# A change to a kernel

A Trainium2 kernel in Tile. Each change is traced through the code before it is run; then its result is given, and at the end why.

## The inputs

From the reference program:

~~~python
D_MODEL = 1024
BATCH = 1
SEQ = 256
DEPTH = 2
HEAD_DIM = 64
MIX_WIDTH = D_MODEL
A_HEADS = MIX_WIDTH // 2 // HEAD_DIM
A_PATTERNS = ((128, 1), (512, 4), (2048, 16))
B_HEADS = MIX_WIDTH // 2 // (2 * HEAD_DIM)
C_HEADS = MIX_WIDTH // HEAD_DIM
C_KV_HEADS = C_HEADS // 4
C_HALF_WINDOW = 128
Q_BLOCK = 128
A_WIDTH = A_HEADS * HEAD_DIM
B_QK_WIDTH = B_HEADS * 2 * HEAD_DIM
B_V_WIDTH = B_HEADS * 2 * HEAD_DIM
EVEN_IN = 3 * A_WIDTH + 2 * B_QK_WIDTH + B_V_WIDTH + MIX_WIDTH
C_KV_WIDTH = C_KV_HEADS * HEAD_DIM
ODD_IN = MIX_WIDTH + 2 * C_KV_WIDTH + MIX_WIDTH
EPS = 1e-6
NEG_INF = -1e30
N_HEADS = 4
MIX_WIDTH_2 = N_HEADS * HEAD_DIM
N_BRANCH = 4
NORM_EPS = 1e-6
MASK_VALUE = -1e30
SB_QBLOCK = 128
RWKV_DECAY_LORA = 64
RWKV_AAA_LORA = 64
RWKV_MV_LORA = 32
RWKV_GATE_LORA = 128
RWKV_GN_EPS = 64e-5
MOBA_BLOCK = 256
MOBA_TOPK = 3
MOBA_QCHUNK = 32
ROPE_THETA = 500000.0
ROPE_DIM = HEAD_DIM // 4
HGRN_CHUNK = 16
D_FF = -(-(8 * D_MODEL) // (3 * 256)) * 256
def setup_inputs(seed=0):
    out = dict(first_inputs(seed))
    for name, value in second_inputs(seed + 1).items():
        if name != "x":
            out[name + "_2"] = value
    return out
def setup_inputs(seed=0):
    import zlib
    import numpy as np
    out = dict(_drawn_inputs(seed))
    spreads = {}
    factors = {'norm_g': 2.787,
     'diff_lq1': 38.607,
     'diff_lk1': 64.0,
     'diff_lq2': 8.0,
     'diff_lk2': 8.0,
     'diff_subln_g': 4.615,
     'c_sink': 3.881,
     'rwkv_a0_2': 2.696,
     'rwkv_k_k_2': 6.616,
     'rwkv_gn_w_2': 6.058,
     'rwkv_gn_b_2': 6.431,
     'rwkv_v0_2': 5.301,
     'hgrn_gn_g_2': 6.281,
     'norm2_g_2': 2.833,
     'final_g_2': 7.972}
    for name, (base, spread) in spreads.items():
        noise = np.random.default_rng([zlib.crc32(name.encode()), seed]).standard_normal(out[name].shape)
        drawn = base * np.exp(spread * noise) if base else spread * noise
        out[name] = jnp.asarray(drawn.astype(out[name].dtype))
    for name, factor in factors.items():
        out[name] = (out[name] * factor).astype(out[name].dtype)
    return out
~~~

## The kernel

This version passes the check below. Parts that the changes do not touch are left out, as marked.

~~~python
import math
from contextlib import ExitStack, contextmanager
import numpy as np
import concourse.bass as bass
import concourse.tile as tile
from concourse import mybir
from concourse._compat import with_exitstack
F32 = mybir.dt.float32
F32R = mybir.dt.float32r
U8 = mybir.dt.uint8
AF = mybir.ActivationFunctionType
OP = mybir.AluOpType
AX = mybir.AxisListType
PSUM = bass.MemoryType.PSUM
S = 256
D = 1024
DEPTH = 2
EPS = 1e-6
BIG = 1e30
KAPPA = math.exp(-0.5)
# ... lines 21 to 26 left out
ROW_OFF = {}
# ... lines 28 to 40 left out
def shape_constants():
# ... lines 42 to 48 left out
    bias = []
    for h in range(8):
        sl = 2.0 ** (-8.0 * (h + 1) / 8)
# ... lines 52 to 56 left out
    bias = np.stack([to_tiles(b) for b in bias]).astype(np.float32)
    j = np.arange(128)
    ident = np.eye(128)
# ... lines 60 to 63 left out
    halves = (j[:, None] // 64 == j[None, :] // 64) * 1.0
# ... lines 65 to 71 left out
    for lv in range(7):
        b = 2 ** lv
        up.append((j[:, None] // (2 * b) == j[None, :] // (2 * b)) & (j[:, None] // b % 2 == 0)
                  & (j[None, :] // b % 2 == 1))
    up = np.stack(up, 1)
    lo = up.transpose(2, 1, 0)
    msk = np.concatenate([up, lo], 1).astype(np.float32).reshape(128, 14 * 128)
# ... lines 79 to 100 stand in the diff
    @contextmanager
    def phase(self, **bufs):
        with ExitStack() as st:
            self.ph = {k: (st.enter_context(self.tc.tile_pool(name=k, bufs=b)), c) for k, (b, c) in bufs.items()}
            yield
    def s2(self, name="s2", dt=F32, tag="s2"):
        pool, c = self.ph[tag]
        t = pool.tile([128, c], dt, name=name, tag=tag)
        return t
    def g2(self, name="g2", dt=F32):
        t = self.p_g.tile([128, 512], dt, name=name, tag="g2")
        return t
    def par(self, name):
        t = self.p_par.tile([128, 512], F32, name=name, tag="par")
        return t
    def big(self, name):
        t = self.p_big.tile([128, D], F32, name=name, tag="big")
        return t
    def ng(self, name):
# ... lines 120 to 126 stand in the diff
        return t
    def mx(self, name="mx"):
        t = self.p_mx.tile([128, 512], F32, name=name, tag="mx")
        return t
    def pair(self, name):
        hi = self.p_act.tile([128, 8, S], F32R, name=name + "h", tag="acth")
        lo = self.p_act.tile([128, 8, S], F32R, name=name + "l", tag="actl")
        return hi, lo
    def row_bc(self, out, name, off, n):
        r = self.a["rows"]
        src = bass.AP(tensor=r.tensor, offset=r.offset + ROW_OFF[name] + off, ap=[[0, 128], [1, n]])
        self.nc.gpsimd.dma_start(out, src)
    def load_consts(self):
        nc, a = self.nc, self.a
        cp = self.p_const
        self.cols = cp.tile([128, N_COLS], F32, name="cols")
        nc.scalar.dma_start(self.cols, a["cols"])
        self.x = cp.tile([128, 2, D], F32, name="xres")
        self.cst = cp.tile([128, N_CST], F32, name="cst")
# ... lines 146 to 152 stand in the diff
            self.nc.sync.dma_start(self.x[:, t, :], self.a["x"][0, t * 128:(t + 1) * 128, :])
    def load_masks(self, after):
        self.nc.vector.tensor_copy(self.cst[:, 256:257], after[:, 0:1])
        self.nc.gpsimd.dma_start(self.cst[:, 256:], self.a["cst"][:, 256:])
        self.msk = self.p_const.tile([128, 14, 128], U8, name="msk")
        for i in range(2):
            m = self.big("mskf")[:, :896]
# ... lines 160 to 162 left out
    def lazily(self, by):
        tc = self.tc
        at = tc.cur_priority
        tc.cur_priority = at + by
        yield
        tc.cur_priority = at
# ... lines 169 to 190 stand in the diff
    def mm3(self, out, ah, al, bh, bl, start, stop, **kw):
        mm = self.nc.tensor.matmul
        mm(out, lhsT=ah, rhs=bh, start=start, stop=False, **kw)
        mm(out, lhsT=ah, rhs=bl, start=False, stop=False, **kw)
        mm(out, lhsT=al, rhs=bh, start=False, stop=stop, **kw)
    def proj_tok(self, act, w, c0, done, skew=False):
# ... lines 197 to 203 stand in the diff
            self.mm3(ps[t], hi[:, k, t * 128:(t + 1) * 128], lo[:, k, t * 128:(t + 1) * 128],
                     wb[k][0], wb[k][1], k == 0, k == 7)
            if skew and k == 7:
                done(t, ps[t])
        if k1 == 8 and not skew:
            for t in range(2):
                done(t, ps[t])
    def proj_fm(self, act, w, c0, done, cols=4, wb=None):
        self.proj_fm_part(act, w, c0, done, 0, 8, [self.mm() for _ in range(cols // 2)], cols, wb)
    def proj_fm_part(self, act, w, c0, done, k0, k1, ps, cols=4, wb=None):
        hi, lo = act
        if wb is None:
            wb = self.block(w, c0, k0, k1)
        for k in range(k0, k1):
            for i in range(cols):
                self.mm3(ps[i // 2][:, (i % 2) * 256:(i % 2) * 256 + 256], wb[k][0][:, i * 128:i * 128 + 128],
                         wb[k][1][:, i * 128:i * 128 + 128], hi[:, k, :], lo[:, k, :],
                         k == 0 and i % 2 == 0, k == 7 and i % 2 == 1, skip_group_check=True)
# ... lines 222 to 251 stand in the diff
        for g in range(0, n, 4):
            m = min(4, n - g)
            ps = self.mx("tr")
            for j in range(m):
                nc.tensor.transpose(ps[:, j * 128:(j + 1) * 128], src[:, (g + j) * 128:(g + j + 1) * 128], self.ident)
            h = hi[:, c0 + g:c0 + g + m, t * 128:(t + 1) * 128]
            l = lo[:, c0 + g:c0 + g + m, t * 128:(t + 1) * 128]
            pv = ps[:, :m * 128].rearrange("p (a b) -> p a b", a=m)
            nc.scalar.copy(h, pv)
            nc.vector.tensor_sub(l, pv, h.bitcast(F32))
    def rstd(self, ss, n, eps, m=1):
# ... lines 263 to 268 left out
    def norm_stat(self, t, junk):
        nc = self.nc
        ss = self.col(2, "ss")
        for j in range(2):
            s = slice(j * 512, j * 512 + 512)
            nc.scalar.activation(junk[:, s], self.x[:, t, s], AF.Square, scale=1.0 / 32, accum_out=ss[:, j:j + 1])
        return self.pow_half(ss[:, 0:1], ss[:, 1:2])
    def pow_half(self, a, b):
        v, r = self.col(1, "var"), self.col(1, "rstd")
        self.nc.vector.tensor_scalar(v, a, EPS, b, op0=OP.add, op1=OP.add)
        self.nc.gpsimd.tensor_tensor(r, v, self.mhalf[:, :1], op=OP.pow)
        return r
    def norm_rows(self, t, g, out, done=None):
        r = self.norm_stat(t, out)
        for j in range(2):
            s = slice(j * 512, j * 512 + 512)
            self.nc.vector.scalar_tensor_tensor(out[:, s], self.x[:, t, s], r, g[:, s], op0=OP.mult, op1=OP.mult)
            if done:
                done(j, s)
    def softmax(self, ps, qT, kT, bias, p, init=3.0e38):
        nc = self.nc
        nc.tensor.matmul(ps, lhsT=qT, rhs=kT, start=True, stop=True)
        nm = self.col(1, "nm")
        nc.vector.tensor_tensor_reduce(out=p, in0=ps, in1=bias, scale=1.0, scalar=init, op0=OP.add, op1=OP.min,
                                       accum_out=nm)
        l = self.col(1, "l")
        nc.scalar.activation(p, p, AF.Exp, bias=nm, scale=-1.0, accum_out=l)
# ... lines 296 to 298 left out
        ps = self.mx("pt")
# ... lines 300 to 308 left out
def v2(t):
    return t.rearrange("p (a b) -> p a b", a=2)
# ... lines 311 to 314 left out
class Mod:
    def __init__(self, n, l):
        self.n, self.l = n, l
        self.G = n.s2(f"G{l}", tag="mod")
        n.row_bc(self.G, "norm_g", l * D, D)
        self.shift, self.gate = n.s2(f"shift{l}", tag="mod"), n.s2(f"gate{l}", tag="mod")
    def src(self, part, half, k, m):
        w = self.n.a["ada_w"]
        ap = [[3 * D, 128], [128 * 3 * D, m], [1, 512]] if m > 1 else [[3 * D, 128], [1, 512]]
        return bass.AP(tensor=w.tensor, ap=ap,
                       offset=w.offset + self.l * D * 3 * D + k * 128 * 3 * D + part * D + half * 512)
# ... lines 326 to 331 left out
    def finish(self, part, half, ps):
        nc = self.n.nc
        s = slice(half * 512, half * 512 + 512)
        if part == 1:
            nc.vector.scalar_tensor_tensor(self.G[:, s], ps, 1.0, self.G[:, s], op0=OP.add, op1=OP.mult)
        elif part == 0:
            nc.scalar.copy(self.shift[:, s], ps)
        else:
            nc.scalar.activation(self.gate[:, s], ps, AF.Copy, scale=0.5)
# ... lines 341 to 346 left out
    def start(self, half, then=None):
        n, nc = self.n, self.n.nc
        bb = [self.row(part, half) for part in range(2)]
        ps = [n.mx("mod"), n.mx("mod")]
        acc = [n.s2("macc", tag="bias") for _ in range(2)]
# ... lines 352 to 358 left out
                    rv = v2(p.tile([128, 1024], F32, name="aw", tag=tag))
# ... lines 360 to 370 left out
        for part in (1, 0):
            nc.tensor.matmul(ps[part], lhsT=n.ones, rhs=acc[part], start=not (part and pe), stop=True)
            self.finish(part, half, ps[part])
    def part(self, part, half):
        n, nc = self.n, self.n.nc
        acc = n.s2("macc", tag="macc")
        for k in range(8):
            w = n.s2("aw", tag="aw")
# ... lines 379 to 409 stand in the diff
        if i < items:
            got.append(first(i))
        if i >= lag:
            second(i - lag, got[i - lag])
            if after:
                after(i - lag)
def pair_out(n, y, sg, col, yT, chunk):
    nc = n.nc
    for t in range(2):
        nc.vector.tensor_mul(y[:, t, :], y[:, t, :], sg[t][:, col:col + 128])
    ps = n.mx("tr")
    for t in range(2):
        nc.tensor.transpose(ps[:, t * 128:t * 128 + 128], y[:, t, :], n.ident)
# ... lines 423 to 429 stand in the diff
    fm = {}
    def fm_done(name, scale):
        def done(i, ps):
            t = n.s2(name)
            if scale is None:
                nc.scalar.copy(t, ps)
            else:
                nc.scalar.activation(t, ps, AF.Copy, scale=scale)
            fm[name, i] = v2(t)
        return done
    tok = {}
    def tok_done(name):
        def done(t, ps):
            o = n.s2(name)
            nc.scalar.copy(o, ps)
            tok[name, t] = o
        return done
    qk = [[n.mm() for _ in range(2)] for _ in range(2)]
    xn = [n.big("xn") for _ in range(2)]
    rs = []
    va = []
    for half in range(2):
# ... lines 452 to 466 left out
    def sg_done(half):
        def done(t, ps):
            o = n.g2("sg")
            silu2(n, ps, o)
            sg[half, t] = o
        return done
    yT = n.pair("yT")
    def scores_a(h):
# ... lines 475 to 477 left out
        rl = n.col(2, "rl")
# ... lines 479 to 486 left out
    def values_a(h, got):
        p, rl = got
# ... lines 489 to 493 left out
        pT = n.s2("pT", tag="pT")
# ... lines 495 to 508 left out
    lv = n.par("lv")
# ... lines 510 to 512 left out
    for i in range(2):
        nc.vector.scalar_tensor_tensor(lv[:, 256:320], lv[:, i * 128:i * 128 + 64], 1.0,
                                       lv[:, i * 128 + 64:i * 128 + 128], op0=OP.mult, op1=OP.mult,
                                       accum_out=lam[:, i:i + 1])
# ... lines 517 to 522 left out
    def scores_b(h):
# ... lines 524 to 544 left out
    def values_b(h, p):
        pT = n.s2("pT", tag="pT")
# ... lines 547 to 549 left out
        ss = n.col(2, "ss")
        for t in range(2):
            c = slice(t * 128, t * 128 + 128)
            for kc in range(2):
                nc.tensor.matmul(pv[:, c], lhsT=pT[:, kc * 256 + t * 128:kc * 256 + t * 128 + 128],
                                 rhs=tok["vb", kc][:, h * 128:h * 128 + 128], start=(kc == 0), stop=(kc == 1))
            nc.scalar.activation(y[:, t, :], pv[:, c], AF.Square, accum_out=ss[:, t:t + 1])
        r = n.rstd(ss, 128, EPS, 2)
        for t in range(2):
            nc.vector.scalar_tensor_tensor(y[:, t, :], pv[:, t * 128:t * 128 + 128], r[:, t:t + 1], sub[:, 128:256],
# ... lines 560 to 577 stand in the diff
        def done(i, ps):
            t = n.s2("q")
            nc.scalar.activation(t, ps, AF.Copy, scale=-0.125)
            fm["q", blk * 2 + i] = v2(t)
        return done
    def k_done(i, ps):
        pv = v2(ps)
        for half in range(2):
            tv = v2(n.s2("kd"))
# ... lines 587 to 590 left out
    def kv_block():
        hi, lo = act
        wb = n.block(w, 1024)
        o = n.s2("v")
        for t in range(2):
            ps = n.mm()
            for k in range(8):
                n.mm3(ps[:, 0:256], hi[:, k, t * 128:t * 128 + 128], lo[:, k, t * 128:t * 128 + 128],
                      wb[k][0][:, 256:512], wb[k][1][:, 256:512], k == 0, k == 7)
            nc.scalar.copy(o[:, t * 256:t * 256 + 256], ps[:, 0:256])
            tok[t] = o[:, t * 256:t * 256 + 256]
        n.proj_fm(act, w, 1024, k_done, cols=2, wb=wb)
    def sg_done(half):
        def done(t, ps):
            o = n.g2("sg")
# ... lines 606 to 611 stand in the diff
    nc.vector.tensor_scalar(sk[:, 16:32], sk[:, 0:16], -1.0, None, op0=OP.mult)
    yT = n.pair("yT")
    n.proj_fm(act, w, 0, q_done(0))
    n.proj_fm(act, w, 512, q_done(1))
    def scores(h):
        g = h // 4
        b = n.dma_bias(12 + h)
        sp = v2(n.mx("sc"))
        p = v2(n.s2("p", tag="p"))
# ... lines 621 to 630 left out
    yp = {}
    st = {}
    def values(h, got):
# ... lines 634 to 639 left out
        pT = n.s2("pT", tag="pT")
        n.transpose_p(p, pT, nc.scalar.copy)
        for t in range(2):
            o = pv[:, t * 128 + hh * 64:t * 128 + hh * 64 + 64]
            for kc in range(2):
                nc.tensor.matmul(o, lhsT=pT[:, kc * 256 + t * 128:kc * 256 + t * 128 + 128],
                                 rhs=tok[kc][:, g * 64:g * 64 + 64], start=(kc == 0), stop=(kc == 1))
            nc.vector.tensor_scalar(yp[h // 2][:, t, hh * 64:hh * 64 + 64], o, den[:, t:t + 1], None, op0=OP.mult)
    def gated(blk):
# ... lines 649 to 665 stand in the diff
    nc.scalar.activation(cs, c, AF.Tanh, scale=0.5)
    nc.vector.scalar_tensor_tensor(cs, cs, 1.0, c, op0=OP.add, op1=OP.mult)
    nc.vector.tensor_scalar(cs, cs, 0.5, None, op0=OP.mult)
    n.cs = cs
# ... lines 670 to 722 stand in the diff
        for g in list(live):
            if next(g, live) is live:
                live.remove(g)
def zsel(ap, b, z):
    return ap.rearrange("p (n z b) -> p n z b", z=2, b=b)[:, :, z, :]
def zsel4(ap, b, z):
    return ap.rearrange("p (g n z b) -> p g n z b", g=4, z=2, b=b)[:, :, :, z, :]
def run4(ap, b):
    return ap.rearrange("p (g n b) -> p g n b", g=4, b=b)
def mask4(n, lv, b, z):
    m = zsel(n.msk[:, lv, :], b, z)
    return bc(m.unsqueeze(1), [128, 4, 64 // b, b])
def pv_causal(n, h, pT, v, c0, pv):
    mm = n.nc.tensor.matmul
    o0, o1 = pv[:, h * 64:h * 64 + 64], pv[:, 256 + h * 64:256 + h * 64 + 64]
    mm(o0, lhsT=pT[:, 0:128], rhs=v[0][:, c0:c0 + 64], start=True, stop=True)
    mm(o1, lhsT=pT[:, 128:256], rhs=v[0][:, c0:c0 + 64], start=True, stop=False)
    mm(o1, lhsT=pT[:, 256:384], rhs=v[1][:, c0:c0 + 64], start=False, stop=True)
def stick_breaking(n, q, k, v, vo, yT, c0):
# ... lines 742 to 748 left out
        for par in range(2):
# ... lines 750 to 771 left out
    for h in range(4):
        ps = n.mx("pt")
# ... lines 774 to 776 left out
        pT = n.s2("pT", tag="tm")
# ... lines 778 to 806 left out
def moba(n, q, k, v, vo, yT, c0):
    nc = n.nc
    rl = n.col(8, "rl")
    got = {}
# ... lines 811 to 820 left out
        got[h] = p
# ... lines 822 to 824 left out
    for h in range(4):
# ... lines 826 to 829 left out
        ps = n.mx("pt")
        for j in range(3):
            nc.tensor.transpose(ps[:, j * 128:j * 128 + 128], p[:, j * 128:j * 128 + 128], n.ident)
        pT = n.s2("pT", tag="tm")
# ... lines 834 to 842 left out
def hgrn(n, l, q, f, key, it, sg, yT, c0):
    nc = n.nc
    mm = nc.tensor.matmul
# ... lines 846 to 851 left out
    qf, kf, ff = fl(q), fl(key), fl(f)
# ... lines 853 to 855 left out
    for par in range(2):
        r = slice(par * 64, par * 64 + 64)
        ps = n.mx("hs")
# ... lines 859 to 866 left out
    tot, b = ff, 1
    for lv in range(7):
        for par in range(2):
# ... lines 870 to 886 left out
        tot, b = nt, 2 * b
        yield
    scx = n.s2("scx", tag="tm")
    for par in range(2):
        r = slice(par * 64, par * 64 + 64)
        ps = n.mx("hs")
# ... lines 893 to 898 left out
        par, p = h % 2, (h // 2) * 128
        o0, o1 = po[:, h * 64:h * 64 + 64], po[:, 256 + h * 64:256 + h * 64 + 64]
        c = slice(h * 64, h * 64 + 64)
        mm(o0, lhsT=sc[par][:, p:p + 128], rhs=it[:, 0, c], start=True, stop=True)
        mm(o1, lhsT=scx[:, par * 256 + p:par * 256 + p + 128], rhs=it[:, 0, c], start=True, stop=False)
        mm(o1, lhsT=sc[par][:, 256 + p:384 + p], rhs=it[:, 1, c], start=False, stop=True)
    o = n.s2("ho", tag="tm")
    nc.scalar.copy(o, po)
    sq = n.s2("hsq", tag="tm")
    nc.scalar.activation(sq, po, AF.Square)
    yield
    ss = n.col(8, "ss")
    nc.vector.tensor_reduce(ss, sq.rearrange("p (a b) -> p a b", a=8), axis=AX.X, op=OP.add)
    r = n.rstd(ss, 64, 1e-6, 8)
# ... lines 913 to 920 stand in the diff
        self.n, self.l = n, l
        nc, a = n.nc, n.a
        self.wa = n.par("wa2")
        nc.gpsimd.dma_start(self.wa[:, 0:256], a["wa2"][l])
        nc.gpsimd.dma_start(self.wa[:, 256:512], a["rwkv_g2_2"][l])
        self.om = n.col(8, "ommu")
        mu = n.ccol("rwkv_mu_2", l * 8, 8)
        nc.vector.tensor_scalar(self.om, mu, -1.0, 1.0, op0=OP.mult, op1=OP.add)
        self.x = {}
    def shift(self, i, ps):
# ... lines 931 to 941 left out
    def run(self, yT, c0):
        n, nc, l = self.n, self.n.nc, self.l
        mm = nc.tensor.matmul
        col = lambda name, p: n.ccol(name, l * 2 + p, 1)
# ... lines 946 to 1063 left out
        for p in range(2):
            for c in range(2):
                s = slice(c * 128, c * 128 + 128)
                pc = cb[:, p * 2 + c:p * 2 + c + 1]
                nc.scalar.activation(pinv[:, p, s], cs[:, p, s], AF.Exp, bias=cb[:, 4 + p * 2 + c:5 + p * 2 + c],
                                     scale=KAPPA)
# ... lines 1070 to 1093 left out
        X, Y = {}, {}
        for c in range(2):
# ... lines 1096 to 1111 left out
            px = n.mx("px")
# ... lines 1113 to 1116 left out
        hd = lambda h: slice(h * 128, h * 128 + 128)
# ... lines 1118 to 1121 left out
        t1 = [n.s2("t1", tag="rt") for _ in range(2)]
        for c in range(2):
            nc.gpsimd.memset(t1[c], 0.0)
# ... lines 1125 to 1131 stand in the diff
                    mm(half(p1[c], h), lhsT=aT(c, h), rhs=zsel(X[c][:, hd(h)], z, 0), start=True, stop=True)
# ... lines 1133 to 1149 stand in the diff
        for c in range(2):
            pr_ = [n.mx("pr"), n.mx("pr")]
            for h in (0, 2, 1, 3):
# ... lines 1153 to 1186 left out
                if c:
                    mm(o, lhsT=ar[c][b0:b0 + 64, p * 256 + 128:p * 256 + 256], rhs=st[b0:b0 + 64, p * 64:p * 64 + 64],
                       start=False, stop=True)
# ... lines 1190 to 1196 stand in the diff
        nc.vector.tensor_reduce(mean, g8(y), axis=AX.X, op=OP.add)
        nc.vector.tensor_scalar(mean, mean, 1.0 / 64, None, op0=OP.mult)
        nc.vector.tensor_tensor(g8(y), g8(y), b8(mean), op=OP.subtract)
        sq = n.s2("ysq", tag="rt")
        nc.scalar.activation(sq, y, AF.Square)
        var = n.col(8, "var")
        nc.vector.tensor_reduce(var, g8(sq), axis=AX.X, op=OP.add)
        rs = n.rstd(var, 64, 64e-5, 8)
# ... lines 1205 to 1210 left out
        nc.vector.tensor_tensor(v2(y), v2(y), bw, op=OP.mult)
        nc.vector.tensor_tensor(v2(y), v2(y), bb, op=OP.add)
# ... lines 1213 to 1218 left out
def second_consts(n):
    nc = n.nc
    cp = n.p_const
# ... lines 1222 to 1236 left out
    nc.vector.tensor_sub(n.lb[:, 2:4], n.lb[:, 2:4], t[:, 2:4])
    nc.vector.tensor_scalar(n.omlb, n.lb, -1.0, 1.0, op0=OP.mult, op1=OP.add)
    nc.vector.tensor_scalar(n.nomlb, n.omlb, -1.0, None, op0=OP.mult)
# ... lines 1240 to 1247 stand in the diff
        vs[t] = n.s2("vs", tag="in")
        nc.scalar.copy(vs[t], ps)
    n.proj_tok(act, w, 512, v_done, skew=True)
    rw = Rwkv(n, l)
    n.proj_fm(act, w, 1536, lambda i, ps: rw.shift(2 + i, ps))
    n.proj_fm(act, w, 1024, lambda i, ps: rw.shift(i, ps))
    def others():
# ... lines 1255 to 1270 left out
        def ig_done(t, ps):
            s = slice(t * 256, t * 256 + 256)
            nc.scalar.copy(it[:, s], ps[:, 0:256])
            th = n.g2("th")[:, :256]
            nc.scalar.activation(th, ps[:, 256:512], AF.Tanh, scale=0.5)
            nc.vector.scalar_tensor_tensor(sg[:, s], th, 1.0, ps[:, 256:512], op0=OP.add, op1=OP.mult)
            nc.vector.tensor_mul(sg[:, s], sg[:, s], gg[:, 0:256])
        n.proj_tok(act, w, 3072, ig_done)
        yield
        yield from hgrn(n, l, v2(hq[0]), v2(hq[1]), v2(key), v2(it), sg, yT, 6)
        qm, km = v2(n.s2("qm", tag="in")), v2(n.s2("km", tag="in"))
        n.proj_tok(act, w, 0, lambda t, ps: rope_T(n, t, ps, qm, km))
# ... lines 1283 to 1292 stand in the diff
    for b, br in enumerate((0, 3, 2, 1)):
        th = {}
        def g_done(half):
            def done(t, ps):
                th[half, t] = n.g2("gate")
                nc.scalar.activation(th[half, t], ps, AF.Tanh, scale=0.5)
            return done
        for half in range(2):
            n.proj_tok(act, w, 3584 + br * D + half * 512, g_done(half))
        wb = a["w_branch_2"][l, br]
        units = [n.unit(bass.AP(tensor=wb.tensor, offset=wb.offset + k * 128 * D, ap=[[D, 128], [1, D]]), (D,))
                 for k in range(2)]
        hi, lo = yT
        for t in range(2):
            for half in range(2):
# ... lines 1308 to 1312 left out
                if b == 0:
                    nc.vector.scalar_tensor_tensor(merged[t][:, s], th[half, t], 1.0, ps, op0=OP.add, op1=OP.mult)
                else:
                    nc.vector.scalar_tensor_tensor(th[half, t], th[half, t], 1.0, ps, op0=OP.add, op1=OP.mult)
                    nc.vector.tensor_add(merged[t][:, s], merged[t][:, s], th[half, t])
    mT = n.pair("mT")
    for t in range(2):
        n.to_T(merged[t], t, mT, 0, 8)
# ... lines 1321 to 1343 stand in the diff
        return hi[:, c], lo[:, c]
# ... lines 1345 to 1376 stand in the diff
def lay_out(inputs):
    f = {k: np.ascontiguousarray(v) for k, v in inputs.items()}
    arrays = {k: f[k] for k in _PASS}
# ... lines 1380 to 1383 left out
    arrays["gu"] = np.stack([f["w_ffn_gate_2"].reshape(DEPTH, D, 11, 256), f["w_ffn_up_2"].reshape(DEPTH, D, 11, 256)],
# ... lines 1385 to 1399 left out
~~~

## The check

Each version is built for the chip and then run in the instruction-level simulator with its race detector on. The run must end, and the outputs must be finite and agree with the reference within bounds. A version can fail by a data race, a semaphore race, a deadlock, NaN or inf, wrong values, a read of memory that it has not written, or a refusal by the build. The simulator fills memory that was never written with NaN and refuses most reads of bytes that still belong to an earlier tile. Tile gives a tile its slot at its first write; tiles of one tag take their slots in the order in which the code first writes them, while other ready work may be reordered; a deadlock over slots is found when the kernel is built. The race detector takes semaphore waits and drains, with what follows from them, as order. Queue order serves between TensorE's matmuls and transposes, except in the row-tile case below; on another engine it does not order a compute instruction's write after an earlier compute instruction's read, whatever the distance. It also counts as data races, when nothing orders them, two engines on one PSUM bank and 32-partition quadrant, reads included; two matmuls from different row tiles of one tiling mode into one bank and quadrant; and two Pool instructions in which different Q7 cores both read or both write the same 16 partitions, the cores being counted from each operand's start partition. A wait on an engine's compute instruction covers its earlier compute instructions. Most reads of SBUF or PSUM bytes last written under another tensor's name are refused, padding included.

## Change 1, to the kernel above

~~~diff
--- before.py
+++ after.py
@@ -79,22 +79,23 @@
     return bias, cst.astype(np.float32), msk
 C_ID, C_ONE, C_STRICT, C_INCL, C_LOWER, C_ZC, C_HALVES, C_COS, C_SIN = 0, 128, 256, 384, 512, 640, 896, 1024, 1056
 N_CST = 1088
-NW = 5
+NR, NH, NL = 3, 5, 5
+LATE = 300
 class Net:
     def __init__(self, ctx, tc, a):
         self.tc, self.nc, self.a = tc, tc.nc, a
         p = lambda name, bufs, **k: ctx.enter_context(tc.tile_pool(name=name, bufs=bufs, **k))
         self.p_const = p("const", 1)
-        self.p_raw = p("raw", 3)
-        self.p_hi = p("whi", NW)
-        self.p_lo = p("wlo", NW)
+        self.p_raw = p("raw", NR)
+        self.p_hi = p("whi", NH)
+        self.p_lo = p("wlo", NL)
         self.p_act = p("act", 2)
         self.p_g = p("gat", 5)
         self.p_big = p("big", 2)
         self.p_ng = p("ng", 1)
         self.p_par = p("par", 3)
         self.ph = {}
-        self.p_col = p("colp", 24)
+        self.p_col = p("colp", 22)
         self.p_mm = p("mm", 4, space=PSUM)
         self.p_mx = p("mx", 4, space=PSUM)
         self.load_consts()
@@ -120,7 +121,7 @@
         t = self.p_ng.tile([128, D], F32, name=name, tag="ng")
         return t
     def col(self, n=1, name="col"):
-        t = self.p_col.tile([128, 32], F32, name=name, tag="col")
+        t = self.p_col.tile([128, 16], F32, name=name, tag="col")
         return t[:, :n]
     def mm(self, name="mm"):
         t = self.p_mm.tile([128, 512], F32, name=name, tag="mm")
@@ -146,7 +147,7 @@
         nc.scalar.dma_start(self.cst[:, :256], a["cst"][:, :256])
         self.ident = self.cst[:, C_ID:C_ID + 128]
         self.ones = self.cst[:, C_ONE:C_ONE + 128]
-        self.mhalf = cp.tile([128, 32], F32, name="mhalf")
+        self.mhalf = cp.tile([128, 8], F32, name="mhalf")
         nc.gpsimd.memset(self.mhalf, -0.5)
     def load_x(self):
         for t in range(2):
@@ -169,22 +170,25 @@
     def ccol(self, name, i=0, n=1):
         o = COL_OFF[name] + i
         return self.cols[:, o:o + n]
-    def unit(self, src, shape):
+    def unit(self, src, shape, pieces=1):
         nc = self.nc
         raw = self.p_raw.tile([128, 1024], F32, name="wr", tag="raw")
         hi = self.p_hi.tile([128, 1024], F32R, name="wh", tag="hi")
         lo = self.p_lo.tile([128, 1024], F32R, name="wl", tag="lo")
         v = (lambda t: t) if len(shape) == 1 else v2
         nc.sync.dma_start(v(raw), src)
-        nc.scalar.copy(hi, raw)
-        nc.vector.tensor_sub(lo, raw, hi.bitcast(F32))
+        m = 1024 // pieces
+        for i in range(0, 1024, m):
+            nc.scalar.copy(hi[:, i:i + m], raw[:, i:i + m])
+            nc.vector.tensor_sub(lo[:, i:i + m], raw[:, i:i + m], hi[:, i:i + m].bitcast(F32))
         return v(hi), v(lo)
-    def block(self, w, c0, k0=0, k1=8):
+    def block(self, w, c0, k0=0, k1=8, pieces=1):
         out = {}
         n = w.shape[-1]
         for k in range(k0, k1, 2):
             o = w.offset + k * 128 * n + c0
-            h, l = self.unit(bass.AP(tensor=w.tensor, offset=o, ap=[[n, 128], [128 * n, 2], [1, 512]]), (2, 512))
+            h, l = self.unit(bass.AP(tensor=w.tensor, offset=o, ap=[[n, 128], [128 * n, 2], [1, 512]]), (2, 512),
+                             pieces)
             for j in range(2):
                 out[k + j] = (h[:, j], l[:, j])
         return out
@@ -197,7 +201,7 @@
         self.proj_tok_part(act, w, c0, done, 0, 8, [self.mm(), self.mm()], skew)
     def proj_tok_part(self, act, w, c0, done, k0, k1, ps, skew=False):
         hi, lo = act
-        wb = self.block(w, c0, k0, k1)
+        wb = self.block(w, c0, k0, k1, 2 if skew else 1)
         order = [(k, t) for t in range(2) for k in range(k0, k1)] if skew else \
             [(k, t) for k in range(k0, k1) for t in range(2)]
         for k, t in order:
@@ -222,30 +226,32 @@
         if k1 == 8:
             for i in range(cols // 2):
                 done(i, ps[i])
-    def proj_acc(self, parts, w, nk, tail, done):
+    def proj_acc(self, parts, w, nk, tail, done, after=None):
         n = w.shape[-1]
         ps = {(t, j): self.mm() for t in range(2) for j in range(2)}
-        def step(k, u, t):
+        us = {}
+        def step(k, t, j):
             ah, al = parts(k, t)
-            for j in range(2):
-                o = slice(j * 512, j * 512 + 512)
-                self.mm3(ps[t, j], ah, al, u[0][:, o], u[1][:, o], k == 0, k == nk - 1)
-        us = {}
+            o = slice(j * 512, j * 512 + 512)
+            self.mm3(ps[t, j], ah, al, us[k][0][:, o], us[k][1][:, o], k == 0, k == nk - 1)
         for k in range(nk):
             us[k] = self.unit(bass.AP(tensor=w.tensor, offset=w.offset + k * 128 * n, ap=[[n, 128], [1, 1024]]),
                               (1024,))
             if k < nk - tail:
                 for t in range(2):
-                    step(k, us[k], t)
-        for t in range(2):
-            for k in range(nk - tail, nk):
-                step(k, us[k], t)
+                    for j in range(2):
+                        step(k, t, j)
+        for t in range(2):
             for j in range(2):
+                for k in range(nk - tail, nk):
+                    step(k, t, j)
                 done(t, j, ps[t, j])
-    def out_proj(self, act, w, done, tail=4):
+            if after:
+                after(t)
+    def out_proj(self, act, w, done, after, tail=4):
         hi, lo = act
         self.proj_acc(lambda k, t: (hi[:, k, t * 128:(t + 1) * 128], lo[:, k, t * 128:(t + 1) * 128]),
-                      w, 8, tail, done)
+                      w, 8, tail, done, after)
     def to_T(self, src, t, act, c0, n):
         nc = self.nc
         hi, lo = act
@@ -379,31 +385,34 @@
             nc.sync.dma_start(w, self.src(part, half, k, 1))
             self.add_k(acc, k, w, k == 0)
         nc.vector.tensor_add(acc[0:1, :], acc[0:1, :], self.row(part, half))
-        ps = n.mx("mod")
-        nc.tensor.matmul(ps, lhsT=n.ones, rhs=acc, start=True, stop=True)
-        self.finish(part, half, ps)
-def ada_norm(n, mod):
-    nc = n.nc
-    act = n.pair("h")
-    for t in range(2):
+        def finish():
+            ps = n.mx("mod")
+            nc.tensor.matmul(ps, lhsT=n.ones, rhs=acc, start=True, stop=True)
+            self.finish(part, half, ps)
+        return finish
+class AdaNorm:
+    def __init__(self, n, mod):
+        self.n, self.mod = n, mod
+        self.act = n.pair("h")
+    def tile(self, t):
+        n, nc = self.n, self.n.nc
         xn = n.big("xn")
         def half_done(j, s):
-            nc.vector.tensor_add(xn[:, s], xn[:, s], mod.shift[:, s])
-            n.to_T(xn[:, s], t, act, j * 4, 4)
-        n.norm_rows(t, mod.G, xn, half_done)
-    return act
+            nc.vector.tensor_add(xn[:, s], xn[:, s], self.mod.shift[:, s])
+            n.to_T(xn[:, s], t, self.act, j * 4, 4)
+        n.norm_rows(t, self.mod.G, xn, half_done)
 def silu2(n, ps, out):
     th = n.g2("th")
     n.nc.scalar.activation(th, ps, AF.Tanh, scale=0.5)
     n.nc.vector.scalar_tensor_tensor(out, th, 1.0, ps, op0=OP.add, op1=OP.mult)
-def gated_out(n, act, w, gate):
+def gated_out(n, act, w, gate, after):
     nc = n.nc
     def done(t, j, ps):
         s = slice(j * 512, j * 512 + 512)
         tmp = n.g2("go")
         nc.vector.tensor_mul(tmp, ps, gate[:, s])
         nc.vector.tensor_add(n.x[:, t, s], n.x[:, t, s], tmp)
-    n.out_proj(act, w, done)
+    n.out_proj(act, w, done, after)
 def pipelined(items, first, second, lag=2, after=None):
     got = []
     for i in range(items + lag):
@@ -423,7 +432,7 @@
     h, l = yT[0][:, chunk, :], yT[1][:, chunk, :]
     nc.scalar.copy(h, ps[:, :256])
     nc.vector.tensor_sub(l, ps[:, :256], h.bitcast(F32))
-def even_layer(n, mod, later):
+def even_layer(n, mod, later, follow):
     nc, a = n.nc, n.a
     act = n.pair("h")
     w = a["ab_w_in"][0]
@@ -560,18 +569,21 @@
                                            op0=OP.mult, op1=OP.mult)
         yb[h] = y
     def after_b(h):
-        later(4 + h)
+        if h < 3:
+            later((4, 5, 99)[h])
         if h == 1:
             for pr in range(4):
                 pair_out(n, ya[pr], [sg[0, 0], sg[0, 1]], pr * 128, yT, pr)
-    pipelined(4, scores_b, values_b, 1, after_b)
+    with n.lazily(-3000):
+        pipelined(4, scores_b, values_b, 1, after_b)
     n.proj_tok(act, w, 3584, sg_done(1))
     for h in range(4):
         pair_out(n, yb[h], [sg[1, 0], sg[1, 1]], h * 128, yT, 4 + h)
-    gated_out(n, yT, a["ab_w_out"][0], mod.gate)
-def odd_layer(n, mod, later):
+    following = follow()
+    gated_out(n, yT, a["ab_w_out"][0], mod.gate, following.tile)
+    return following
+def odd_layer(n, act, mod, later, follow):
     nc, a = n.nc, n.a
-    act = ada_norm(n, mod)
     w = a["c_w_in"][0]
     fm, tok, sg = {}, {}, {}
     def q_done(blk):
@@ -606,6 +618,7 @@
             silu2(n, ps, o)
             sg[half, t] = o
         return done
+    n.proj_tok(act, w, 1536, sg_done(0), skew=True)
     kv_block()
     sk = n.par("sk")
     n.row_bc(sk[:, 0:16], "c_sink", 0, 16)
@@ -649,17 +662,18 @@
         for pr in range(4):
             pair_out(n, yp[blk * 4 + pr], [sg[blk, 0], sg[blk, 1]], pr * 128, yT, blk * 4 + pr)
     def after(h):
-        if h in (1, 3):
+        if h in (1, 3, 5):
             later(h // 2)
         if h == 11:
             gated(0)
-    n.proj_tok(act, w, 1536, sg_done(0))
     n.proj_tok(act, w, 2048, sg_done(1))
     with n.lazily(-3000):
         pipelined(16, scores, values, 2, after)
     gated(1)
-    gated_out(n, yT, a["c_w_out"][0], mod.gate)
-def first_block(n, upto=None):
+    following = follow()
+    gated_out(n, yT, a["c_w_out"][0], mod.gate, following.tile)
+    return following
+def first_block(n):
     nc = n.nc
     c = n.ccol("c", 0, 8)
     cs = n.p_const.tile([128, 8], F32, name="cs")
@@ -670,53 +684,69 @@
     n.csB = n.ng("csB")
     nc.vector.tensor_copy(n.csB.rearrange("p (a b) -> p a b", a=8), bc(cs.unsqueeze(2), [128, 8, 128]))
     mods = [Mod(n, 0)]
+    todo = [(0, 2, 0), (0, 2, 1), (1, 1, 0), (1, 1, 1), (1, 0, 0), (1, 0, 1), (1, 2, 0), (1, 2, 1)]
+    open_ = []
     def later(i):
-        if i < 2:
-            mods[0].part(2, i)
-        else:
-            if i == 2:
-                mods.append(Mod(n, 1))
-            if i < 6:
-                mods[1].part((1, 0)[i // 2 - 1], i % 2)
-    even_layer(n, mods[0], later)
-    if upto == "even":
-        return
-    odd_layer(n, mods[1], lambda i: mods[1].part(2, i))
-    return double_norm(n, "norm1_g_2", 0, mods[1].gate)
-def plain_norm(n, name, off):
-    act = n.pair("h")
-    g = n.ng("ng")
-    n.row_bc(g, name, off, D)
-    for t in range(2):
+        if open_:
+            open_.pop()()
+        if i == 2:
+            mods.append(Mod(n, 1))
+        if i < len(todo):
+            m, part, half = todo[i]
+            open_.append(mods[m].part(part, half))
+    ada = even_layer(n, mods[0], later, lambda: AdaNorm(n, mods[1]))
+    return odd_layer(n, ada.act, mods[1], lambda i: later(6 + i),
+                     lambda: DoubleNorm(n, "norm1_g_2", 0, mods[1].gate)).act
+class PlainNorm:
+    def __init__(self, n, name, off):
+        self.n = n
+        self.act = n.pair("h")
+        self.g = n.ng("ng")
+        n.row_bc(self.g, name, off, D)
+    def tile(self, t):
+        n = self.n
         xn = n.big("xn")
-        n.norm_rows(t, g, xn, lambda j, s: n.to_T(xn[:, s], t, act, j * 4, 4))
-    return act
-def double_norm(n, name, off, late):
-    nc = n.nc
-    act = n.pair("h")
-    f, g = n.s2("fg", tag="mod"), n.ng("ng")
-    n.row_bc(f, "final_g", 0, D)
-    nc.vector.tensor_copy(g[:, 0:1], late[:, 0:1])
-    n.row_bc(g, name, off, D)
-    halves = [slice(0, 512), slice(512, 1024)]
-    for t in range(2):
+        n.norm_rows(t, self.g, xn, lambda j, s: n.to_T(xn[:, s], t, self.act, j * 4, 4))
+class DoubleNorm:
+    def __init__(self, n, name, off, late):
+        self.n = n
+        self.act = n.pair("h")
+        self.f, self.g = n.s2("fg", tag="mod"), n.ng("ng")
+        n.row_bc(self.f, "final_g", 0, D)
+        n.nc.vector.tensor_copy(self.g[:, 0:1], late[:, 0:1])
+        n.row_bc(self.g, name, off, D)
+    def tile(self, t):
+        n, nc = self.n, self.n.nc
+        halves = [slice(0, 512), slice(512, 1024)]
         y = n.big("y")
         junk = n.s2("junk", tag="mod")
         for s in halves:
-            nc.vector.tensor_mul(y[:, s], n.x[:, t, s], f[:, s])
-        r1 = n.norm_stat(t, junk)
-        sy = n.col(2, "ssy")
+            nc.vector.tensor_mul(y[:, s], n.x[:, t, s], self.f[:, s])
+        ss = n.col(4, "ss")
         for j, s in enumerate(halves):
-            nc.scalar.activation(junk[:, s], y[:, s], AF.Square, scale=1.0 / 32, accum_out=sy[:, j:j + 1])
-        nc.vector.tensor_scalar(sy, sy, r1, r1, op0=OP.mult, op1=OP.mult)
-        r2 = n.pow_half(sy[:, 0:1], sy[:, 1:2])
+            nc.scalar.activation(junk[:, s], n.x[:, t, s], AF.Square, scale=1.0 / 32, accum_out=ss[:, j:j + 1])
+            nc.scalar.activation(junk[:, s], y[:, s], AF.Square, scale=1.0 / 32, accum_out=ss[:, 2 + j:3 + j])
+        v = n.col(2, "var")
+        nc.vector.tensor_scalar(v[:, 0:1], ss[:, 0:1], EPS, ss[:, 1:2], op0=OP.add, op1=OP.add)
+        nc.vector.scalar_tensor_tensor(v[:, 1:2], v[:, 0:1], EPS, ss[:, 2:3], op0=OP.mult, op1=OP.add)
+        nc.vector.tensor_add(v[:, 1:2], v[:, 1:2], ss[:, 3:4])
+        r = n.col(2, "rstd")
+        nc.gpsimd.tensor_tensor(r, v, n.mhalf[:, :2], op=OP.pow)
         for s in halves:
-            nc.scalar.activation(n.x[:, t, s], y[:, s], AF.Copy, scale=r1)
-        nc.vector.tensor_mul(r2, r2, r1)
+            nc.scalar.activation(n.x[:, t, s], y[:, s], AF.Copy, scale=r[:, 0:1])
         for j, s in enumerate(halves):
-            nc.vector.scalar_tensor_tensor(y[:, s], y[:, s], r2, g[:, s], op0=OP.mult, op1=OP.mult)
-            n.to_T(y[:, s], t, act, j * 4, 4)
-    return act
+            nc.vector.scalar_tensor_tensor(y[:, s], y[:, s], r[:, 1:2], self.g[:, s], op0=OP.mult, op1=OP.mult)
+            n.to_T(y[:, s], t, self.act, j * 4, 4)
+class LastNorm:
+    def __init__(self, n, out):
+        self.n, self.out = n, out
+        self.g = n.ng("ng")
+        n.row_bc(self.g, "final_g_2", 0, D)
+    def tile(self, t):
+        n = self.n
+        xn = n.big("xn")
+        n.norm_rows(t, self.g, xn,
+                    lambda j, s: n.nc.sync.dma_start(self.out[0, t * 128:(t + 1) * 128, s], xn[:, s]))
 def weave(a, b):
     live = [a, b]
     while live:
@@ -913,8 +943,9 @@
     ov = o.rearrange("p (a b) -> p a b", a=8)
     nc.vector.tensor_tensor(ov, ov, bc(r.unsqueeze(2), [128, 8, 64]), op=OP.mult)
     nc.vector.tensor_mul(o, o, sg)
-    for t in range(2):
-        n.to_T(o[:, t * 256:t * 256 + 256], t, yT, c0, 2)
+    with n.lazily(LATE):
+        for t in range(2):
+            n.to_T(o[:, t * 256:t * 256 + 256], t, yT, c0, 2)
     yield
 class Rwkv:
     def __init__(self, n, l):
@@ -1125,7 +1156,7 @@
         for lv in range(1, 7):
             z = 1 << lv
             half = lambda t, h: t[:, h * 64:h * 64 + 64].rearrange("p (n b) -> p n b", b=z)
-            p1, p23 = {}, {}
+            p1 = {}
             for c in range(2):
                 p1[c] = n.mx("p1")
                 for h in range(4):
@@ -1133,17 +1164,18 @@
                 nc.scalar.copy(zsel4(t1[c], z, 0), run4(p1[c][:, 0:256], z))
             yield
             for c in range(2):
-                p23[c] = n.mx("p23")
+                p3 = n.mx("p3")
                 for h in range(4):
-                    mm(half(p23[c], h), lhsT=t1[c][:, hd(h)], rhs=zsel(Y[c][:, hd(h)], z, 1), start=True, stop=True)
-                if lv < 6:
+                    mm(half(p3, h), lhsT=t1[c][:, hd(h)], rhs=zsel(Y[c][:, hd(h)], z, 1), start=True, stop=True)
+                nc.vector.copy_predicated(zsel4(Y[c], z, 1), mask4(n, lv, z, 1), run4(p3[:, 0:256], z))
+            yield
+            if lv < 6:
+                for c in range(2):
+                    px = n.mx("px")
                     for h in range(4):
-                        mm(half(p23[c], 4 + h), lhsT=Y[c][:, hd(h)], rhs=zsel(t1[c][:, hd(h)], z, 0),
-                           start=True, stop=True)
-                    nc.vector.copy_predicated(zsel4(X[c], z, 0), mask4(n, 7 + lv, z, 0),
-                                              run4(p23[c][:, 256:512], z))
-                nc.vector.copy_predicated(zsel4(Y[c], z, 1), mask4(n, lv, z, 1), run4(p23[c][:, 0:256], z))
-            yield
+                        nc.tensor.transpose(px[:, hd(h)], Y[c][:, hd(h)], n.ident)
+                    nc.scalar.copy(X[c], px)
+                yield
         yield
         y = n.s2("yr", tag="rl")
         st = None
@@ -1190,7 +1222,7 @@
             yv = y[:, c * 256:c * 256 + 256].rearrange("p (h d) -> p h d", h=4)
             for hh in range(2):
                 nc.scalar.copy(yv[:, hh:4:2, :], v2(py[hh][:, 0:128]))
-        yield
+        yield True
         g8 = lambda t: t.rearrange("p (a b) -> p a b", a=8)
         b8 = lambda t: bc(t.unsqueeze(2), [128, 8, 64])
         mean = n.col(8, "mean")
@@ -1240,8 +1272,6 @@
 def mixer_layer(n, l, act):
     nc, a = n.nc, n.a
     w = a["w_in_2"][l]
-    if act is None:
-        act = plain_norm(n, "norm1_g_2", l * D)
     yT = n.pair("yT")
     vs = {}
     def v_done(t, ps):
@@ -1283,10 +1313,14 @@
         yield
         yield from moba(n, qm, km, vs, 256, yT, 4)
     def first(gen):
+        by = -4000
         while True:
-            with n.lazily(-4000):
-                if next(gen, gen) is gen:
-                    return
+            with n.lazily(by):
+                got = next(gen, gen)
+            if got is gen:
+                return
+            if got:
+                by = LATE
             yield
     weave(first(rw.run(yT, 2)), others())
     merged = [n.big("merged") for _ in range(2)]
@@ -1321,23 +1355,36 @@
     def done(t, j, ps):
         s = slice(j * 512, j * 512 + 512)
         nc.vector.scalar_tensor_tensor(n.x[:, t, s], ps, 0.5, n.x[:, t, s], op0=OP.mult, op1=OP.add)
-    n.out_proj(mT, a["w_out_2"][l], done)
-def ffn_layer(n, l):
+    following = PlainNorm(n, "norm2_g_2", l * D)
+    n.out_proj(mT, a["w_out_2"][l], done, following.tile)
+    return following.act
+def ffn_layer(n, l, act, follow):
     nc, a = n.nc, n.a
-    act = plain_norm(n, "norm2_g_2", l * D)
     w = a["gu"][l]
     ff = {}
-    def g_done(b):
-        def done(t, ps):
-            sl = n.g2("sil")
-            nc.scalar.activation(sl[:, 0:256], ps[:, 0:256], AF.Silu)
-            nc.vector.tensor_mul(sl[:, 0:256], sl[:, 0:256], ps[:, 256:512])
-            n.to_T(sl[:, 0:256], t, (v2(ff[b][0]), v2(ff[b][1])), 0, 2)
+    def tok_done(t, ps):
+        sl = n.g2("sil")
+        nc.scalar.activation(sl[:, 0:256], ps[:, 0:256], AF.Silu)
+        nc.vector.tensor_mul(sl[:, 0:256], sl[:, 0:256], ps[:, 256:512])
+        n.to_T(sl[:, 0:256], t, (v2(ff[0][0]), v2(ff[0][1])), 0, 2)
+    def fm_done(b):
+        sl = n.g2("sil")
+        def done(i, ps):
+            if i == 0:
+                nc.scalar.activation(sl, ps, AF.Silu)
+            else:
+                hi, lo = ff[b]
+                nc.vector.tensor_mul(sl, sl, ps)
+                nc.scalar.copy(hi, sl)
+                nc.vector.tensor_sub(lo, sl, hi.bitcast(F32))
         return done
     for b in range(11):
         t = n.s2("ff", F32R, tag="ff")
         ff[b] = t[:, 0:512], t[:, 512:1024]
-        n.proj_tok(act, w, b * 512, g_done(b), skew=(b == 0))
+        if b == 0:
+            n.proj_tok(act, w, b * 512, tok_done, skew=True)
+        else:
+            n.proj_fm(act, w, b * 512, fm_done(b))
     def parts(k, t):
         hi, lo = ff[k // 2]
         c = slice((k % 2) * 256 + t * 128, (k % 2) * 256 + t * 128 + 128)
@@ -1345,32 +1392,23 @@
     def done(t, j, ps):
         c = slice(j * 512, j * 512 + 512)
         nc.vector.tensor_add(n.x[:, t, c], n.x[:, t, c], ps)
-    n.proj_acc(parts, a["w_ffn_down_2"][l], 22, 5, done)
+    following = follow()
+    n.proj_acc(parts, a["w_ffn_down_2"][l], 22, 5, done, following.tile)
+    return following
 @with_exitstack
-def tile_two_blocks(ctx: ExitStack, tc: tile.TileContext, a, out, upto=None):
+def tile_two_blocks(ctx: ExitStack, tc: tile.TileContext, a, out):
     n = Net(ctx, tc, a)
-    with n.phase(mod=(4, D), aw=(3, 512), macc=(1, 512), bias=(3, 512), p=(5, 512), pT=(2, 512), yp=(8, 256),
+    with n.phase(mod=(4, D), aw=(3, 512), macc=(2, 512), bias=(3, 512), p=(4, 512), pT=(2, 512), yp=(8, 256),
                  s2=(12, 512)):
-        act = first_block(n, upto)
-    if upto is None or upto.startswith("2"):
-        second_consts(n)
-        for l in range(DEPTH):
-            with n.phase(rt=(20, 512), rl=(3, 512), tm=(5, 512), tot=(2, 256), **{"in": (9, 512)}):
-                mixer_layer(n, l, act if l == 0 else None)
-            with n.phase(ff=(11, D)):
-                ffn_layer(n, l)
-            if upto == "2l0":
-                break
-        else:
-            g = n.ng("fg")
-            n.row_bc(g, "final_g_2", 0, D)
-            for t in range(2):
-                xn = n.big("xn")
-                n.norm_rows(t, g, xn)
-                tc.nc.sync.dma_start(out[0, t * 128:(t + 1) * 128, :], xn)
-            return
-    for t in range(2):
-        tc.nc.sync.dma_start(out[0, t * 128:(t + 1) * 128, :], n.x[:, t, :])
+        act = first_block(n)
+    second_consts(n)
+    for l in range(DEPTH):
+        with n.phase(rt=(18, 512), rl=(3, 512), tm=(5, 512), tot=(2, 256), **{"in": (9, 512)}):
+            act = mixer_layer(n, l, act)
+        with n.phase(ff=(11, D)):
+            follow = (lambda: PlainNorm(n, "norm1_g_2", D)) if l == 0 else (lambda: LastNorm(n, out))
+            last = ffn_layer(n, l, act, follow)
+            act = getattr(last, "act", None)
 _PASS = ["x", "ada_w", "ab_w_in", "ab_w_out", "c_w_in", "c_w_out", "w_branch_2", "w_out_2",
          "w_ffn_down_2", "rwkv_g2_2", "rwkv_v1_2", "rwkv_v2_2"]
 W_IN_ORDER = [(1792, 2304), (512, 768), (2304, 2560), (768, 1792), (0, 512), (2560, 3584), (3584, 7680)]
~~~

### Trace

**1. Hunks in order.**
- Constants: NR, NH, NL = 3, 5, 5 and LATE = 300; `colp` goes from 24 to 22 slots; col tile from 32 to 16 wide; `mhalf` from 32 to 8 wide.
- `unit`/`block`: optional pieces over raw/hi/lo halves; skewed projections use 2.
- `proj_acc`: tail order becomes t, j, k, with an `after(t)` hook.
- `Mod.part`: returns `finish`; acc in tag macc (now 2 slots).
- `AdaNorm`, `PlainNorm`, `DoubleNorm`, `LastNorm`: the norm of tile t runs inside the preceding projection (tags acth/actl, big, mod, ng, col, mx).
- Even/odd layers: `later` is rescheduled, scores_b runs under `lazily(-3000)`, and the sg projection moves ahead of `kv_block`.
- hgrn and the end of Rwkv: LATE priority.
- Rwkv level loop: X is now the transpose of Y.
- FFN: blocks 1 to 10 use `proj_fm`.
- Driver: `upto` is removed; p 5 to 4, rt 20 to 18, macc 1 to 2.

**2. Space.** macc adds one 512-column fp32 tile and p drops one. rt and colp shrink. No pool grows otherwise, so no sum is needed.

**3. Narrow columns.** Does any visible slice exceed the new widths? The printed col requests are 1, 2, 4 and 8. `rstd` is called with m = 2 or 8, and `mhalf[:, :2]` and `[:, :1]` fit in 8. The body of `rstd` and several col requests are left out; nothing printed exceeds 16.

**4. Pieces in `unit`.** With pieces=2, m = 512 and i = 0, 512. ACT writes `hi[:, 0:512]`, then DVE reads `raw[:, 0:512]` and that hi slice and writes lo; likewise 512:1024. All 1024 columns are written before `v(hi)` is read, and Tile tracks each RAW. A skewed block of 8 k's uses 4 units, within 5 slots.

**5. `proj_acc`.** Four mm tiles hold (t, j), filling the 4 slots. For out_proj, nk = 8 and tail = 4: k = 0..3 run all four (t, j); k = 4..7 stay in 4 of 5 hi/lo slots. Then (0,0) runs k = 4,5,6,7 and `done(0,0)`, then (0,1), then `after(0)`, then t = 1. `start` is at k == 0 only and stop at k == nk-1, each group in its own bank. For the FFN, tail 5 holds units 17..21 in exactly 5 slots; does anything need a sixth before release? `after(0)` calls only norms, which take no unit. No cycle.

**6. Hook data.** `after(0)` reads `n.x[:, 0, :]` after `done(0,0)` and `done(0,1)`. DoubleNorm tile 0 overwrites `n.x[:, 0]`, while later `done(1, j)` touches only `n.x[:, 1]`. The split by t keeps the values right.

**7. acth/actl, two slots.** The order is even h, yT, Ada act, odd yT, Double act, mixer yT, mT, Plain act, next act. Ada act needs even h free: its last reader is `proj_tok(act, w, 3584, ...)`, written before the out projection. Plain act is first written after mT is full, when mixer yT has had its last branch read. The FFN's next act needs mT, consumed by out_proj. Never three live.

**8. mod, four slots.** First writes run G0, shift0, gate0, G1, shift1, gate1, fg, junk, junk. When shift1 comes, G0 and shift0 have served the even norm. Gate1 comes in the odd layer, after Ada has read G1/shift1 and gated_out has read gate0. In DoubleNorm the live set is gate1, fg, junk, junk: four exactly, and junk waits on earlier releases only.

**9. ng, one slot.** csB is followed by DoubleNorm's g, whose first write is `tensor_copy(self.g[:, 0:1], late[:, 0:1])`. csB's last use is in `Mod.start`, in the even layer. In the odd layer `later(6+i)` at h = 1, 3, 5 gives 6, 7, 8, so parts (1,2,0) and (1,2,1), which fill the gate read as `late`, precede `follow()`. AdaNorm takes no ng. Each later g follows the previous one's last tile.

**10. `later`.** i = 0 opens (0,2,0); i = 1 pops its finish and opens (0,2,1); i = 2 pops, appends Mod 1, opens (1,1,0); ... 5 opens (1,0,1); 99 at h = 2 pops it. In the odd layer, 6 opens (1,2,0), 7 pops and opens (1,2,1), 8 pops. Every finish runs before its gate, G or shift is read. The calls for 0..3 lie in lines left out; the old `later` also needed those indices there. At most one acc is open across a call, so macc fits.

**11. DoubleNorm arithmetic.** Old: r2·r1 with r2 = (s·r1² + EPS)^-½. With r1² = 1/v0, the product is (s + EPS·v0)^-½. New: `v[:, 1:2]` = v0·EPS + ss2, then + ss3; pow gives both. x = y·r1 and y·(r1r2)·g are as before. Each ss column is written by an accum_out before use; Pool reads only SBUF.

**12. Rwkv levels.** Is X = Yᵀ exact? Old X block: Yᵀ·t1 with t1 = A·X, so X·A·X if Yᵀ = X. Y block: t1ᵀ·Y = (AX)ᵀY, its transpose. The masks agree: `lo = up.transpose(2, 1, 0)`. For lv = 1..5 the transpose supplies the same X the next p1 reads; at lv = 6 X was not updated before either. The four transposes fill px columns 0:512, one bank, then ACT copies to X. These four transposes do not accumulate, so bit clearing within the bank does no harm. PSUM mx takes two p1, then p3s, then px, each read promptly. The starting X and Y are in lines left out, but the old recurrence already relied on their being transposes.

**13. FFN feature-major.** `proj_fm` puts weight columns 0:256 in ps[0] (gate) and 256:512 in ps[1] (up), each [128, 2×256 tokens]. `done(0)` writes all of sl; `done(1)` multiplies and splits into hi/lo of 512. `parts` reads `(k % 2) * 256 + t * 128`, matching (chunk, token). For k = 0 the i = 0 matmul starts and clears the bank; i = 1 without start meets clear bits in disjoint columns and overwrites, which is how the Trainium skill's PSUM page describes two groups sharing a bank. sl is read with one PSUM operand only: legal. Block 0 keeps token order into the same layout.

**14. g2 and p.** Moving sg(0) ahead of kv_block: th, sg00, th, sg01, th, sg10, th, sg11 peaks at 5 of 5. p at lag 2 in the odd layer holds 3 of 4; scores_b at lag 1 returns one p per head, with its internals left out. rt's full live set is also left out.

**15. Priorities.** `lazily` contains no yield in hgrn. `first` reads got after the block and switches `by` on `yield True`; other yields give None. Delayed to_T still takes its mx slot in code order, and its inputs do not depend on later tiles, so no cycle appears.

**16. LastNorm.** Each half of xn is stored after its multiply; the four stores cover disjoint parts of `out`.

**17. Weighing.** No fault follows from the printed lines. The riskiest new access is the full overwrite of X by `nc.scalar.copy(X[c], px)`, closed by the transposed masks and the symmetric recurrence. Remaining doubt lies in the reduced rt, p and colp counts, whose users are partly left out. The forecast is a pass.

Verdict before the run: it passes the check (chance of passing: 82 in 100).

### Result

The version passed the check.

## Why change 1 passed

A near version deadlocked:

~~~text
DeadlockException: Deadlock detected!
Tile bias_2602 (needed by I-2603, InstDMACopy from kernel.py::308) is waiting for a slot of tag 'bias' (without tag= or offset=, a tile's tag is its name) of pool 'bias' (bufs=3); all of that tag's slots are held by bias_1536, bias_1655, bias_2582.
Tile yb_1491 (needed by I-1495, InstActivation from kernel.py::558) is waiting for a slot of tag 'yp' of pool 'yp' (bufs=4); all of that tag's slots are held by ya_674, ya_767, ya_860, ya_940.
[cut]
~~~

From that version to this one (the hunks that bear on the fault; 13 others are left out):

~~~diff
--- before.py
+++ after.py
@@ -563,9 +570,11 @@
         yb[h] = y
     def after_b(h):
-        later(4 + h)
+        if h < 3:
+            later((4, 5, 99)[h])
         if h == 1:
             for pr in range(4):
                 pair_out(n, ya[pr], [sg[0, 0], sg[0, 1]], pr * 128, yT, pr)
-    pipelined(4, scores_b, values_b, 1, after_b)
+    with n.lazily(-3000):
+        pipelined(4, scores_b, values_b, 1, after_b)
     n.proj_tok(act, w, 3584, sg_done(1))
     for h in range(4):
@@ -1379,10 +1399,10 @@
 def tile_two_blocks(ctx: ExitStack, tc: tile.TileContext, a, out):
     n = Net(ctx, tc, a)
-    with n.phase(mod=(4, D), aw=(3, 512), macc=(1, 512), bias=(3, 512), p=(4, 512), pT=(2, 512), yp=(4, 256),
+    with n.phase(mod=(4, D), aw=(3, 512), macc=(2, 512), bias=(3, 512), p=(4, 512), pT=(2, 512), yp=(8, 256),
                  s2=(12, 512)):
         act = first_block(n)
     second_consts(n)
     for l in range(DEPTH):
-        with n.phase(rt=(16, 512), rl=(3, 512), tm=(5, 512), tot=(2, 256), **{"in": (9, 512)}):
+        with n.phase(rt=(18, 512), rl=(3, 512), tm=(5, 512), tot=(2, 256), **{"in": (9, 512)}):
             act = mixer_layer(n, l, act)
         with n.phase(ff=(11, D)):
~~~

The place at fault is tag yp. By the order of `pipelined(4, scores_b, values_b, 1, after_b)`, `values_b(0)` and `values_b(1)` precede the `if h == 1:` loop that runs `pair_out` on the four ya tiles. The first yb tile is therefore first written while all four ya are still unread. `yp=(8, 256)` gives four ya and four yb a slot each. That number stood in the starting kernel and is kept on the phase line this change edits.

The near version had `yp=(4, 256)`. Its message says yb_1491, needed by the activation I-1495, waits while ya_674, ya_767, ya_860 and ya_940 hold every slot. That activation is likely the Square in `values_b(0)`. The release of the ya tiles stands later in the code; likely the `pair_out` tiles of tag mx queue behind `pv` tiles whose readers need yb. The cut part of the message may show that link. The bias_2602 wait is likely a consequence: bias has 3 slots in both versions.

Rule, from the check's text: a tile takes its slot at first write, tags keep code order, and the build finds the deadlock. Eight slots alone on the near version: not run.

On a chip. No chip run of this version is shown, and a pass in the simulator leaves that open.

The trace in hindsight. Steps 5 to 8, 10, 12 and 14 carry the forecast and hold on recount: 4 mm tiles, 5 units in the FFN tail, `later` at 6, 7 and 8, at most 5 of 5 g2. The gap is tag yp, never counted: in code order, four ya plus the two yb written before the `pair_out` loop need 6 of the 8 slots. Steps 3, 10, 12 and 14 lean on left-out lines (`rstd`, `later` 0 to 3, the first X and Y, `scores_b`), and step 17 admits the doubt over rt, p and colp. The pass settles those counts for the build and the simulator.

To carry over. When a software pipeline is re-prioritised or a pool resized, count for each tag the tiles first written before the code that last reads the earlier ones; here two yb are first written before the four ya are read out.
